# A change to a kernel

A Trainium2 kernel in raw Bass. Each change is traced through the code before it is run; then its result is given, and at the end why.

## The inputs

From the reference program:

~~~python
D_MODEL = 1024
BATCH = 1
SEQ = 512
DEPTH = 1
DEC_BATCH = 8
DEC_SEQ = 8
PAST_LEN = 1024
PAGE_SIZE = 128
N_META = 16
HEAD_DIM = 64
N_HEADS = D_MODEL // 128
N_KV = N_HEADS // 4
Q_PER_KV = N_HEADS // N_KV
WINDOW = 128
ATT_BLOCK = 128
GLA_HEADS = 4
GLA_DK = D_MODEL // 2
GLA_DV = D_MODEL
GLA_HK = GLA_DK // GLA_HEADS
GLA_HV = GLA_DV // GLA_HEADS
GLA_RANK = 16
GLA_TAU = 16.0
GLA_CHUNK = 64
N_GROUPS = 4
EXP_PER_GROUP = 8
N_EXPERTS = N_GROUPS * EXP_PER_GROUP
TOP_K = 2
D_EXPERT = D_MODEL // 4
DN_ALPHA = (2.0 * DEPTH) ** 0.25
DN_BETA = (8.0 * DEPTH) ** -0.25
EPS = 1e-5
IN_WIDTHS = (N_HEADS * HEAD_DIM, N_KV * HEAD_DIM, N_KV * HEAD_DIM, GLA_DK, GLA_DK, GLA_DV, GLA_RANK, GLA_DV, 2 * D_MODEL)
kernel_name = "hybrid_swa_gla_hmoe_decoder_step"
~~~

The reference program's inputs, by name, type and shape:

~~~text
x_prompt: float32 [1, 512, 1024]
x_sample: float32 [8, 8, 1024]
state_swa_k: float32 [1, 8, 128, 2, 64]
state_swa_v: float32 [1, 8, 128, 2, 64]
state_gla: float32 [1, 8, 4, 128, 256]
meta_tokens: float32 [16, 1024]
ln_emb_g: float32 [1024]
ln_emb_b: float32 [1024]
w_in: float32 [1, 1024, 5904]
b_gate: float32 [1, 2048]
attn_sink: float32 [1, 8]
w_alpha2: float32 [1, 16, 512]
b_alpha: float32 [1, 512]
gla_norm_g: float32 [1, 1024]
w_attn_br: float32 [1, 512, 1024]
w_gla_br: float32 [1, 1024, 1024]
w_out: float32 [1, 1024, 1024]
ln1_g: float32 [1, 1024]
ln1_b: float32 [1, 1024]
w_router_group: float32 [1, 1024, 4]
b_router_group: float32 [1, 4]
w_router_expert: float32 [1, 1024, 32]
b_router_expert: float32 [1, 32]
w_exp_gate: float32 [1, 32, 1024, 256]
w_exp_up: float32 [1, 32, 1024, 256]
w_exp_down: float32 [1, 32, 256, 1024]
ln2_g: float32 [1, 1024]
ln2_b: float32 [1, 1024]
~~~

## The kernel

This version passes the check below. Parts that the changes do not touch are left out, as marked.

~~~python
import concourse.bass as bass
from concourse import mybir
from contextlib import ExitStack
P = 128
D = 1024
KC = D // P
SEQ, NB_S, T_S, N_META = 512, 8, 8, 16
NS = NB_S * T_S
TQ = SEQ + NS
T = TQ + N_META
TILES = 5
ROWS = [P, P, P, P, NS]
# ... lines 13 to 17 left out
HEADS, N_KV, HD, WINDOW = 8, 2, 64, 128
GH, HK, HV = 4, 128, 256
CH = 64
NCH = SEQ // CH
RANK = 16
N_EXP, N_GRP, EPG, F = 32, 4, 8, 256
# ... lines 24 to 26 left out
MAX_PAIRS = 33
FIXED = 15
NSLOT = 3
# ... lines 30 to 36 stand in the diff
PLACE = [0, 1, 2, 4, 3, 5]
OUT_PLACE = [0, 1, 2, 3]
CONST = {}
_at = 0
for _n, _w in (("ident", 128), ("tri", 128), ("ones", 128), ("scan", T), ("bias", 2048), ("sbias", 272),
               ("cmask", 64), ("smask", 64), ("bmask", 8), ("i4", 4), ("i8", 8), ("i4v", 20), ("inval", 10), ("restart", 160), ("vals", 10), ("pid", 1), ("plow", 1), ("eid", 32), ("e31", 32),
               ("iota", COLS), ("place", 128)):
# ... lines 44 to 123 left out
def layout():
    at = {}
# ... lines 126 to 129 left out
        at[n] = top
        top += -(-w * 4 // 32) * 32
    at["end"] = top
    def inside(base, items):
        x = at[base]
        for n, w in items:
            at[n] = x
            x += -(-w * 4 // 32) * 32
        return x
# ... lines 139 to 144 left out
    at["hlo_ln"] = at["lng"]
    e1 = inside("R", [("qT", 4 * SEQ), ("qs", 4 * NS), ("kT", T), ("v", TILES * P), ("vm", P), ("vn", 8 * P), ("ktok", 2 * P), ("X", 0)])
    assert inside("X", [("dx", 2 * T), ("dt", 2 * T), ("den", 2 * T)]) <= top
    assert inside("X", [("S", 3 * 512), ("PT", 3 * 512), ("sbk", 8 * P), ("sbv", 8 * P), ("kbT", 8 * P), ("stat", 3 * 16)]) <= top
    assert inside("R", [("sgA", 4 * HQ), ("sgB", 4 * HQ), ("ya_hi", 4 * TQ)]) <= top
    assert inside("R", [("h1", TILES * D), ("h1T", 8 * TQ)]) <= top
    at["gaT"] = at["yaT"]
    inside("yaT", [("rs", 4 * TQ)])
    GU, DN, mid = KC * 512 * 4, 2 * D * 4, at["ring"] + 4 * 4 * SLOT
    for x, n in ((0, 0), (GU, 1), (3 * GU, 2)):
        at[f"wgu{n}"] = mid + x
    at["wd0"], at["wd1"], at["wd2"] = mid + 2 * GU, mid + 2 * GU + DN, mid + 4 * GU - DN
    at["wgu2"] = mid + 2 * GU + 2 * DN
    at["wd2"] = at["wgu2"] + GU
    assert at["wd2"] + DN <= at["yaT"]
# ... lines 160 to 170 stand in the diff
    at["Pv0"] = at["XT"] + 4 * KC * P
    assert at["XT"] >= at["rowhot"] and at["XT"] % 32 == 0 and at["rowhot"] + 4 * 10 * P <= at["const"] + 4 * CONST["cmask"][0]
    assert at["Pv0"] + 4 * D <= at["const"] + 4 * CONST["bmask"][0]
    return at
def decoder_kernel(nc, A, O):
    f32, i32 = mybir.dt.float32, mybir.dt.int32
    ALU, ACT, AX = mybir.AluOpType, mybir.ActivationFunctionType, mybir.AxisListType
    ORDER = job_order()
    INDEX = {k: n for n, (k, _) in enumerate(ORDER)}
# ... lines 180 to 187 left out
    AT = layout()
    ctx = ExitStack()
    with ctx:
        arena_base = -(-nc.sbuf_base // 32) * 32
        ctx.enter_context(nc.sbuf_tensor("arena", [P, AT["end"] // 4], f32))
        views = []
        def sb(name, shape, dt=f32):
            n = 1
            for x in shape[1:]:
                n *= x
            views.append(name)
            ap = nc.alloc_sbuf_tensor_at(f"{name}_{len(views)}", [P, n], dt, offset=arena_base + AT[name])[:, :]
            if len(shape) == 3:
                ap = ap.rearrange("p (a b) -> p a b", b=shape[2])
            if len(shape) == 4:
                ap = ap.rearrange("p (a b c) -> p a b c", b=shape[2], c=shape[3])
            return ap
        def rounded(name, shape):
            return sb(name, shape, f32r)
        def sem(name):
            return ctx.enter_context(nc.semaphore(name))
# ... lines 209 to 214 left out
        ident, tri, ones = cst("ident"), cst("tri"), cst("ones")
        bias = cst("bias").rearrange("p (h k c) -> p h k c", h=4, k=2)
        sbias = cst("sbias").rearrange("p (k c) -> p k c", k=2)
        lng, lnb = sb("lng", [P, D]), sb("lnb", [P, D])
# ... lines 219 to 232 left out
        yaT = sb("yaT", [P, 4, TQ])
# ... lines 234 to 239 left out
        S, PT = sb("S", [P, 3, 512]), sb("PT", [P, 3, 4 * P])
        sbk, sbv, kbT = sb("sbk", [P, 8, P]), sb("sbv", [P, 8, P]), sb("kbT", [P, 8, P])
        stat = sb("stat", [P, 3, 16])
        kem, am = sb("kem", [P, 2, 5, P]), sb("am", [P, 2, 4 * P + NS])
        Sp, s0, kes = sb("Sp", [P, 9, 256]), sb("s0", [P, 8, 256]), sb("kes", [P, 8, P])
        qz, junk = sb("qz", [P, 576]), sb("junk", [P, 256])
        sgA, sgB = sb("sgA", [P, 4, HQ]), sb("sgB", [P, 4, HQ])
        h1 = sb("h1", [P, TILES, D])
        mix_hi, mix_lo = rounded("gv", [P, 8, TQ]), rounded("osb", [P, 8, TQ])
        wo_hi = [rounded(n, [P, 2, SLOT]) for n in ("hT", "gq")]
# ... lines 250 to 253 left out
        rstd = small[:, 214:224]
        epsc = small[:, 224:226]
        wgu = [[sb(f"wgu{2 * n + a}", [P, 2, KC, F]) for a in range(2)] for n in range(NSLOT)]
# ... lines 257 to 270 stand in the diff
        def scratch(n):
            o = rs_off[0]
            rs_off[0] += n
            assert rs_off[0] <= 4 * TQ
            return rs_base[:, o:o + n]
        R = {}
        for n, w in (("lg", 5 * 36), ("gmax", 5), ("gt", 20), ("gmin", 5), ("goh", 20), ("eg", 20), ("gsum", 5),
                     ("pr", 160), ("ein", 40), ("m1", 5), ("t8", 40), ("mn", 5), ("oh1", 40), ("oh2", 40), ("m2", 5),
                     ("ex", 5), ("w1", 5), ("M12", 320), ("M", 160), ("cnt", 32), ("nt", 32), ("inc", 32), ("C", 160), ("V", 160),
                     ("t320", 320), ("e10", 10), ("p10", 10), ("slot", 10), ("pair", 10), ("val", 30),
                     ("hot", 10 * COLS), ("eg1", 1)):
            R[n] = scratch(w)
        psum = [ctx.enter_context(nc.psum_tensor(f"bank{n}", [P, 512], f32)) for n in range(NBANK)]
        last_bank = psum[NBANK - 1]
        def bank(key):
            return psum[INDEX[key] % NBANK]
# ... lines 287 to 297 left out
        ln_in = sem("ln_in")
# ... lines 299 to 325 left out
        dec_ready = sem("dec_ready")
        exp_ready = sem("exp_ready")
        qk_ready = sem("qk_ready")
# ... lines 329 to 335 stand in the diff
        s0_in = sem("s0_in")
        s0_out = sem("s0_out")
        sp_out = sem("sp_out")
# ... lines 339 to 351 left out
        hot_ready = sem("hot_ready")
# ... lines 353 to 355 left out
        wg_in = [sem(f"wg_in{n}") for n in range(NSLOT)]
        wg_in2 = [sem(f"wg_in2{n}") for n in range(NSLOT)]
        wd_in = [sem(f"wd_in{n}") for n in range(NSLOT)]
        gu_full = [sem(f"gu_full{n}") for n in range(NSLOT)]
        dn_full = [sem(f"dn_full{n}") for n in range(NSLOT)]
# ... lines 361 to 366 stand in the diff
        silu_done, act_done, at_done = sem("silu_done"), sem("act_done"), sem("at_done")
        w_ready = sem("w_ready")
        y_rows = sem("y_rows")
        out_done = sem("out_done")
# ... lines 371 to 377 stand in the diff
            eng.wait_ge(act_drained if DRAINER[key] == "A" else dve_drained, DRAINS[key])
        def wait_inputs(eng):
            for i in range(TILES):
# ... lines 381 to 414 left out
        def parts(n):
            w = RANK if n == "ga" else 256
            _, low, high = flat(n)
# ... lines 418 to 430 left out
        def y_place(g):
            return (g % NY, g // NY) if isinstance(g, int) else (FIXED % NY, g + (FIXED // NY - FIXED))
        def prev_place(g):
            return (g % NP, (g + 1) // NP) if isinstance(g, int) else (FIXED % NP, g + ((FIXED + 1) // NP - FIXED))
        def wait_previous(eng, g):
            n, k = prev_place(g)
            eng.wait_ge(prev_in[n], k * 16)
# ... lines 438 to 441 left out
        def wo_parts(x, kc):
            at, i, c = OUT_PLACE[2 * x + kc // 4], kc // 4, slice(kc % 4 * 512, kc % 4 * 512 + 512)
# ... lines 444 to 449 left out
        def _(sp):
# ... lines 451 to 455 left out
            sp.dma_start(const[:, 0:384], A["const"][:, 0:384]).then_inc(const_in, 16)
            sp.dma_start(vec, A["vec"]).then_inc(const_in, 16)
            for c, n in enumerate(CHUNKS):
                if c == 0:
                    sp.wait_ge(x_in[0], 16)
                    sp.dma_start(chunk("q0")[:, :, 0:P], A["w_q"].rearrange("(k p) n -> p k n", p=P)[:, :, 0:P])\
                      .then_inc(q_in, 16)
                    sp.wait_ge(x_in[2], 16)
                if c == 1:
                    wait_inputs(sp)
                if c >= RING:
                    wait_full(sp, LAST_USE[c - RING][1])
                for place, src in chunk_parts(n)[1]:
                    sp.dma_start(place, src).then_inc(wchunk[c % RING], 16)
                if n == "q1":
                    sp.dma_start(const[:, 384:CONST_W], A["const"][:, 384:CONST_W]).then_inc(tables_in, 16)
            wait_full(sp, ("gB", 7, 1))
            wo_half_in(0)
            wait_full(sp, ("bA", 7, 1))
            wo_half_in(1)
            def gate_up_part(e, n, a, part):
                kcs = slice(4 * part, 4 * part + 4)
                for half, w in enumerate(("w_exp_gate", "w_exp_up")):
                    src = A[w][0][e, :, :].rearrange("e (p k) f -> p (e k) f", p=P)[:, kcs, :]
                    sp.dma_start(wgu[n][a][:, half, kcs], src).then_inc((wg_in if part == 0 else wg_in2)[n], 16)
# ... lines 481 to 486 left out
            def expert(g, a):
                return slice(g + 16 * a, g + 16 * a + 1)
            wait_full(sp, ("bB", 7, 1))
            sp.wait_ge(h_back, 16 * TILES)
            gate_up_in(expert(0, 0), 0, 0)
            wait_full(sp, ("mix", 0, TILES - 1))
            gate_up_in(expert(0, 1), 0, 1)
            wait_full(sp, ("mix", 1, TILES - 1))
# ... lines 495 to 498 left out
            for a in range(2):
                down_in(expert(1, a), 1, a)
            wait_full(sp, ("rt", TILES - 1))
            sp.wait_ge(gathered[0], 16)
            gate_up_in(expert(2, 0), 2, 0)
            down_in(expert(2, 0), 2, 0)
            gate_up_in(expert(2, 1), 2, 1)
            down_in(expert(2, 1), 2, 1)
            def pair_gate_up_in(g, experts):
                n, k = use(g, NSLOT)
                sp.wait_ge(gu_full[n], k)
                for part in range(2):
                    for a in range(2):
                        gate_up_part(experts[a], n, a, part)
            def pair_down_in(g, experts):
                n, k = use(g, NSLOT)
# ... lines 515 to 522 stand in the diff
            sp.wait_ge(list_ready, 1)
            pairs = sp.value_load(lst[0:1, 128:129], min_val=FIXED + 1, max_val=MAX_PAIRS)
            with sp.Fori(FIXED, pairs) as g:
                both = [bass.ds(sp.value_load(lst[0:1, bass.ds(g * 2 + a, 1)], min_val=0, max_val=N_EXP - 1), 1)
# ... lines 527 to 533 stand in the diff
            wait_inputs(pool)
            pool.dma_start(w2[:, :], A["w_alpha2"][0]).then_inc(w2_in, 16)
            pool.dma_start(lng, A["ln_emb_g"].partition_broadcast(P)).then_inc(ln_in, 16)
            pool.dma_start(lnb, A["ln_emb_b"].partition_broadcast(P)).then_inc(ln_in, 16)
            for i in range(TILES):
                cols = slice(i * P, i * P + ROWS_ALL[i])
                pool.wait_ge(h_hi2, i + 1)
                pool.tensor_tensor(hT_lo[:, 4:8, cols], hx[:, 4:8, cols], hT_hi[:, 4:8, cols], ALU.subtract)\
# ... lines 542 to 549 left out
            pool.dma_start(y_d[0:SEQ, :], A["x_prompt"][0]).then_inc(y_set, 16)
            pool.dma_start(y_d[SEQ:TQ, :], A["x_sample"].rearrange("b t d -> (b t) d")).then_inc(y_set, 16)
            wait_job(pool, ("v", 4))
            pool.dma_start(vm[0:N_META, :], v[NS:NS + N_META, 4, :]).then_inc(rows_moved, 16)
# ... lines 554 to 582 left out
            pool.dma_start(lng, A["ln1_g"][0].partition_broadcast(P)).then_inc(ln_in, 16)
            pool.dma_start(lnb, A["ln1_b"][0].partition_broadcast(P)).then_inc(ln_in, 16)
# ... lines 585 to 590 left out
            pool.dma_start(lng, A["ln2_g"][0].partition_broadcast(P)).then_inc(ln_in, 16)
            pool.dma_start(lnb, A["ln2_b"][0].partition_broadcast(P)).then_inc(ln_in, 16)
# ... lines 593 to 595 left out
            def hold(g):
                if not isinstance(g, int):
                    pool.sem_inc(pool_held, 1)
            def gather(g, rows):
                n, _ = x_place(g)
                pool.indirect_dma_start(out=Xg[:, n, :], out_offset=None, in_=h1_d[:, :],
                                        in_offset=bass.IndirectOffsetOnAxis(ap=rows, axis=0),
                                        bounds_check=TQ - 1, oob_is_err=False).then_inc(gathered[n], 16)
            def send(g, rows):
                n, _ = y_place(g)
                pool.wait_ge(y_rows, g + 1)
                hold(g)
                pool.indirect_dma_start(out=y_d[:, :], out_offset=bass.IndirectOffsetOnAxis(ap=rows, axis=0),
                                        in_=Yt[:, n, :], in_offset=None,
                                        bounds_check=TQ - 1, oob_is_err=False).then_inc(y_sent[n], 16)
            def previous(g, rows):
                n, k = y_place(g - 1) if isinstance(g, int) else (FIXED % NY, g + (FIXED // NY - FIXED - 1))
                pool.wait_ge(y_sent[n], k * 16 + 16)
                hold(g)
                n, k = prev_place(g)
# ... lines 616 to 634 stand in the diff
                send(g, tbi[:, 1, g:g + 1])
                if g + NX <= FIXED:
                    gather(g + NX, tbi[:, 0, g + NX:g + NX + 1])
# ... lines 638 to 664 stand in the diff
        @block.scalar
        def _(act):
            chain = [0]
            def link(ins):
                chain[0] += 1
                ins.then_inc(act_chain, 1)
                act.wait_ge(act_chain, chain[0])
            for i in range(TILES):
                if i < 4:
                    act.dma_start(h[:, i, :], A["x_prompt"][0, i * P:i * P + P, :]).then_inc(x_in[i], 16)
                else:
                    act.dma_start(h[0:NS, i, :], A["x_sample"].rearrange("b t d -> (b t) d")).then_inc(x_in[i], 16)
                    act.dma_start(h[NS:NS + N_META, i, :], A["meta_tokens"]).then_inc(x_in[i], 16)
# ... lines 678 to 689 left out
            def squares(i):
                r = ROWS_ALL[i]
                link(act.activation(gq_flat[0:r, 0:D], h[0:r, i, :], ACT.Square, bias=mv[0:r, i, 0:1],
                                    accum_out=mv[0:r, i, 1:2]))
                act.wait_ge(eps_set, 1)
                act.activation(rstd[0:r, 5 + i:6 + i], mv[0:r, i, 1:2], ACT.Sqrt, scale=1.0 / D, bias=epsc[0:r, 0:1])\
                   .then_inc(ln_sum, 1)
# ... lines 697 to 700 left out
            src, _, dst = first_queries()
            act.activation(dst, src, ACT.Copy).then_inc(q_high, 1)
            act.wait_ge(const_in, 16 * 2)
            def high(n):
# ... lines 705 to 708 left out
                src, _, dst = flat(n) if k else second_queries()
# ... lines 710 to 761 left out
            def logs(pair):
                for g in pair:
# ... lines 764 to 766 left out
                    for x in range(2):
                        key = ("la", g, x)
                        wait_full(act, key)
                        act.activation(dx[:, b, x * HA:x * HA + HA], bank(key)[:, 0:HA], ACT.Identity,
                                       bias=vc("balpha")[:, g:g + 1]).then_inc(act_drained, 1)
# ... lines 772 to 778 left out
                for g in pair:
                    act.activation(dt_[:, g % 2, :], dt_[:, g % 2, :], ACT.Ln, bias=1.0).then_inc(log_ready, 1)
# ... lines 781 to 800 left out
            for u in range(n + 2):
                if u < n:
# ... lines 803 to 805 left out
                    if kind == "p":
                        lo = 0 if a else WINDOW - N_META
                        for kv in range(2):
                            pv = S[:, u % 3, kv * 256 + lo:kv * 256 + 256]
                            act.activation(pv, pv, ACT.Exp, bias=st[:, 2 + kv:3 + kv], accum_out=st[:, 6 + kv:7 + kv])
                        act.activation(st[:, 8:10], st[:, 4:6], ACT.Exp).then_inc(p_exp, 1)
                    else:
                        pv = S[:, u % 3, 0:136]
# ... lines 814 to 846 left out
            for g in range(GH):
# ... lines 848 to 861 left out
                for i in range(5):
# ... lines 863 to 866 left out
                    ins = act.activation(junk[0:r, :], osb[0:r, i, g * HV:g * HV + HV], ACT.Square,
                                         accum_out=ss[0:r, 4 * i + g:4 * i + g + 1])
# ... lines 869 to 881 left out
            act.activation(ya_hi, yaT, ACT.Copy).then_inc(ya_high, 1)
            for y in range(4):
                if y:
                    high(f"gatesB{y}")
                for name, dst, o in (("gA", sgA, 0), ("gB", sgB, 8)):
                    for n in range(4):
# ... lines 888 to 890 left out
                        drain((name, m, x), dst[:, n, :], bank((name, m, x))[:, 0:HQ], func=ACT.Sigmoid,
                              bias=vc("bgate")[:, o + m:o + m + 1])
# ... lines 893 to 931 left out
            def drain_xt(g):
                act.wait_ge(xt_full, g + 1)
                act.activation(XT[:, 0:4, :], psum[0][:, :].rearrange("p (k c) -> p k c", k=4), ACT.Copy)\
                   .then_inc(xt_act, 1)
                xv = Xg[:, x_place(g)[0], :]
                act.activation(xv, xv, ACT.Copy, scale=ALPHA / 2).then_inc(x_scaled, 1)
            def silu(g):
                n, k = use(g, NSLOT)
                act.wait_ge(gu_full[n], k + 1)
                if not isinstance(g, int) or g:
                    act.wait_ge(act_done, g)
                act.activation(sil, psum[2 + use(g, 2)[0]][:, 0:F], ACT.Silu).then_inc(silu_done, 1)
            def drain_at(g):
                act.wait_ge(at_full, g + 1)
# ... lines 946 to 961 stand in the diff
            for g in range(FIXED):
# ... lines 963 to 980 stand in the diff
            def link(ins):
                chain[0] += 1
                ins.then_inc(dve_chain, 1)
                dve.wait_ge(dve_chain, chain[0])
# ... lines 985 to 989 left out
            def normalise(n, buf, i, r):
                dve.wait_ge(ln_std, (i + 2) // 2 if n == 0 else 3 + i + 1)
                link(dve.reciprocal(rstd[0:r, i:i + 1], rstd[0:r, 5 + i:6 + i]))
                return dve.tensor_scalar(buf[0:r, i, :], buf[0:r, i, :], mv[0:r, i, 0:1], rstd[0:r, i:i + 1],
                                         ALU.subtract, ALU.mult)
# ... lines 995 to 1013 left out
            def low(n):
                dve.wait_ge(w_hi, CHUNKS.index(n) + 1)
                src, dst, high = flat(n) if n != "q0" else second_queries()
                dve.tensor_tensor(dst, src, high, ALU.subtract).then_inc(w_split, 1)
# ... lines 1018 to 1033 left out
            dve.tensor_tensor(dst, src, high, ALU.subtract).then_inc(q_split, 1)
# ... lines 1035 to 1073 left out
            def scale_rows(i):
                r = ROWS[i]
                link(dve.tensor_tensor(h[0:r, i, :], h[0:r, i, :], lng[0:r, :], ALU.mult))
                dve.tensor_tensor(h[0:r, i, :], h[0:r, i, :], lnb[0:r, :], ALU.add).then_inc(h_scaled, 1)
# ... lines 1078 to 1092 left out
            dve.wait_ge(ln_in, 32)
# ... lines 1094 to 1112 left out
            drain(("ktok", 1), ktok[0:NS, 1, :], bank(("ktok", 1))[0:NS, 0:P])
            low("gv3")
            n = len(UNITS)
            for u in range(n + 3):
                if u < n:
# ... lines 1118 to 1121 left out
                    if kind == "p":
                        lo = 0 if a else WINDOW - N_META
                        sv = S[:, u % 3, :].rearrange("p (k c) -> p k c", k=2)[:, :, lo:256]
                        dve.tensor_tensor(sv, bank(key)[:, :].rearrange("p (k c) -> p k c", k=2)[:, :, lo:256],
                                          bias[:, b, :, lo:256], ALU.add).then_inc(dve_drained, 1)
# ... lines 1127 to 1160 left out
                if 0 <= w < n:
                    kind, a, b = UNITS[w]
                    kv = b // 2 if kind == "p" else b
                    rows = slice(HD * kv, HD * kv + HD)
                    src = bank(("o", w))
                    if kind == "p":
                        hl = 2 * (b % 2)
                        drain(("o", w), yaT[rows, hl:hl + 2, a * P:a * P + P],
# ... lines 1169 to 1180 left out
            for g in range(GH):
# ... lines 1182 to 1188 left out
                dve.tensor_copy(qz[:, :].rearrange("p (b r) -> p b r", r=72)[:, :, 0:T_S],
                                gq[:, g, SEQ:TQ].rearrange("p (b t) -> p b t", t=T_S)).then_inc(kes_ready, 1)
# ... lines 1191 to 1254 left out
            for i in range(TILES):
                cols = slice(i * P, i * P + ROWS[i])
                dve.wait_ge(yg_high, i + 1)
                dve.tensor_tensor(yg_lo[:, :, cols], sg[:, :, cols], yg_hi[:, :, cols], ALU.subtract).then_inc(yg_split, 1)
            dve.wait_ge(ya_high, 1)
            dve.tensor_tensor(ya_lo, yaT, ya_hi, ALU.subtract).then_inc(ya_split, 1)
# ... lines 1261 to 1288 left out
            def mixed_low(i):
                cols = slice(i * P, i * P + ROWS[i])
                dve.wait_ge(mix_high, i + 1)
                dve.tensor_tensor(mix_lo[:, :, cols], mixT[:, :, cols], mix_hi[:, :, cols], ALU.subtract).then_inc(mix_split, 1)
# ... lines 1293 to 1299 left out
            dve.tensor_copy(R["val"][:, 0:10], cst("vals"))
            link(dve.memset(R["lg"], 0.0))
            dve.wait_ge(h_back, 16 * TILES)
            dve.wait_ge(ln_in, 64)
# ... lines 1304 to 1319 left out
            for i in range(TILES):
# ... lines 1321 to 1339 left out
                dve.tensor_tensor(h1[0:r, i, :], h1[0:r, i, :], lnb[0:r, :], ALU.add).then_inc(h1_ready, 1)
            logits(4)
            wait_job(dve, ("rt", 4))
# ... lines 1343 to 1367 left out
            dve.tensor_tensor(R["ex"], R["m2"], R["m1"], ALU.subtract).then_inc(rt_exp_in, 1)
# ... lines 1369 to 1382 left out
            link(dve.tensor_tensor(R["e10"], R["e10"], cst("inval"), ALU.add))
            key = ("cnt",)
            wait_full(dve, key)
            dve.tensor_scalar(R["cnt"], bank(key)[:, 0:32], 1.0, 0.5, ALU.max, ALU.subtract).then_inc(dve_drained, 1)
# ... lines 1387 to 1402 left out
            link(dve.tensor_tensor(R["slot"], R["p10"], R["e10"], ALU.add))
            link(dve.tensor_scalar(R["pair"], R["slot"], 63.5, 1.0 / P, ALU.subtract, ALU.mult))
            link(dve.tensor_scalar(R["pair"], R["pair"], ROUND, ROUND, ALU.add, ALU.subtract))
            link(dve.scalar_tensor_tensor(R["p10"], R["pair"], -float(P), R["slot"], ALU.mult, ALU.add))
            def ten(ap, n):
                return ap.rearrange("p (c n) -> p c n", n=1).broadcast_to([P, ap.shape[1], n])
# ... lines 1409 to 1423 stand in the diff
                   .then_inc(hot_ready, 1)
            dve.wait_ge(rt_exp, 1)
            link(dve.tensor_reduce(R["gsum"], v3("eg", 4), AX.X, ALU.add))
            link(dve.tensor_scalar(R["w1"], R["ex"], 1.0, None, ALU.add))
# ... lines 1428 to 1434 stand in the diff
            key = ("tbl",)
            wait_full(dve, key)
            dve.tensor_scalar(tbi[:, 0:2, :].rearrange("p c g -> p (c g)"), bank(key)[:, 0:2 * COLS], float(PAD_ROW), None,
# ... lines 1438 to 1443 stand in the diff
            dve.tensor_copy(tbi[:, 2, :], second)
            link(dve.tensor_scalar(prompt, second, float(SEQ), float(2 * PAD_ROW), ALU.is_lt, ALU.mult))
            dve.scalar_tensor_tensor(tbi[:, 3, :], second, -float(SEQ), prompt, ALU.add, ALU.add).then_inc(finish_ready, 1)
            link(dve.tensor_scalar(lst[0:1, 128:129], R["inc"][0:1, 31:32], float(FIXED + 1), None, ALU.add))
            key = ("tbw",)
            wait_full(dve, key)
            dve.tensor_copy(tbw[:, :], last_bank[:, 0:COLS])
            dve.tensor_copy(lst[0:1, 0:128], last_bank[0:1, P:2 * P]).then_inc(dve_drained, 1)
            wait_job(dve, key)
            dve.sem_inc(list_ready, 1)
            def drain_xt(g):
                dve.wait_ge(xt_full, g + 1)
                dve.tensor_copy(XT[:, 4:8, :], psum[1][:, :].rearrange("p (k c) -> p k c", k=4)).then_inc(xt_dve, 1)
            def gate(g):
                dve.wait_ge(silu_done, g + 1)
                if not isinstance(g, int) or g:
                    dve.wait_ge(at_full, g)
                dve.tensor_tensor(act_, psum[2 + use(g, 2)[0]][:, F:2 * F], sil, ALU.mult).then_inc(act_done, 1)
            def scaled(g, weight):
                n, k = use(g, NSLOT)
                xv, yv = Xg[:, x_place(g)[0], :], Yt[:, y_place(g)[0], :]
                dve.wait_ge(x_scaled, g + 1)
                wait_y_free(dve, g)
                dve.wait_ge(dn_half, g + 1)
                dve.scalar_tensor_tensor(yv[:, 0:512], psum[5][:, :], weight, xv[:, 0:512], ALU.mult, ALU.add)
# ... lines 1469 to 1491 stand in the diff
            dve.wait_ge(ln_in, 96)
            for n in range(NP):
                dve.memset(Pv[n], 0.0)
# ... lines 1495 to 1519 stand in the diff
                n = INDEX[key]
                if n >= NBANK:
                    wait_job(pe, ORDER[n - NBANK][0])
# ... lines 1523 to 1617 left out
            def scores(u):
                kind, a, b = UNITS[u]
                bk = open_bank(("s", u))
                if kind == "p":
                    rows = slice(HD * (b // 2), HD * (b // 2) + HD)
# ... lines 1623 to 1654 left out
            def values(u):
# ... lines 1656 to 1659 left out
                rows = bk[HD * kv:HD * kv + HD, :]
# ... lines 1661 to 1696 left out
            for g in range(GH):
# ... lines 1698 to 1712 left out
                for c in range(-1, NCH):
# ... lines 1714 to 1723 left out
                    if n >= 0:
                        _, t, x = beside_states(g)[n]
# ... lines 1726 to 1816 left out
            for i in range(TILES + 1):
# ... lines 1818 to 1823 left out
                if i:
# ... lines 1825 to 1830 left out
                    for x in range(2):
                        bk = open_bank(("h1T", j, x))
                        for k in range(4):
# ... lines 1834 to 1859 stand in the diff
                if not isinstance(g, int) or g:
                    pe.wait_ge(xt_act, g)
                    pe.wait_ge(xt_dve, g)
                for k in range(KC):
                    ins = pe.transpose(psum[k // 4][:, k % 4 * P:k % 4 * P + P], Xg[:, m, k:D:KC], ident)
                ins.then_inc(xt_full, 1)
            def gate_up(g):
                n, k = use(g, NSLOT)
# ... lines 1868 to 1871 left out
                for kc in range(KC):
                    if kc == KC // 2:
                        pe.wait_ge(wg_in2[n], k * 64 + 64)
                    for a in range(2):
# ... lines 1876 to 1881 stand in the diff
                for k in range(2):
                    ins = pe.transpose(psum[4][:, k * P:k * P + P], act_[:, k:F:2], ident)
                ins.then_inc(at_full, 1)
            def down(g):
                n, k = use(g, NSLOT)
                pe.wait_ge(at_done, g + 1)
                pe.wait_ge(wd_in[n], k * 32 + 32)
                if not isinstance(g, int) or g:
                    pe.wait_ge(y_rows, g)
                for half in range(2):
                    for kc in range(2):
                        for a in range(2):
                            t = slice(64 * a, 64 * a + 64)
                            ins = pe.matmul(psum[5 + half][t, :], aT[:, kc, t], wd[n][a][:, kc, 512 * half:512 * half + 512],
                                            start=(kc == 0), stop=(kc == 1))
# ... lines 1897 to 1899 left out
            turn_x(0)
            gate_up(0)
            turn_x(1)
            for g in range(FIXED):
# ... lines 1904 to 1919 stand in the diff
    def put(n, a):
        o, w = CONST[n]
        c[:, o:o + w] = np.asarray(a, np.float32).reshape(a.shape[0], -1) if a.shape[0] == P else a
    p = np.arange(P)
    put("ident", np.eye(P))
# ... lines 1925 to 1927 left out
    scan[0:SEQ:CH] = 0
    scan[SEQ:TQ:T_S] = 0
# ... lines 1930 to 1957 left out
    at = np.arange(64)
# ... lines 1959 to 2006 left out
~~~

## The check

Each version is built for the chip and then run in the instruction-level simulator with its race detector on. The run must end, and the outputs must be finite and agree with the reference within bounds. A version can fail by a data race, a semaphore race, a deadlock, NaN or inf, wrong values, a read of memory that it has not written, or a refusal by the build. The simulator fills memory that was never written with NaN and refuses most reads of bytes that still belong to an earlier tile.

## Change 1, to the kernel above

~~~diff
--- before.py
+++ after.py
@@ -30,7 +30,7 @@
 COLS = MAX_PAIRS + 1
 NX, NY, NP = 4, 1, 2
 ROUND = 12582912.0
-PAD_ROW = 4096
+PAD_ROW = 2048
 NBANK = 8
 RING = 4
 SLOT = KC * 256
@@ -160,11 +160,13 @@
     at["wgu3"], at["wd3"], at["wd4"] = at["ring"], at["ring"] + GU, at["ring"] + GU + DN
     assert at["wd4"] + DN <= mid
     at["wgu4"], at["onepair"] = at["osb"], at["osb"] + GU
+    at["Ut1"] = at["onepair"]
+    assert at["Ut1"] + 4 * D <= at["R"]
     assert at["onepair"] + 4 * 10 * 3 * COLS <= at["R"]
     inside("h1", [("Xg", NX * D), ("Yt", NY * D)])
     at["wgu5"], at["wd5"] = at["h1T"], at["h1T"] + GU
     assert at["wd5"] + DN <= top
-    inside("yaT", [("sil", F), ("act", F), ("aT", F), ("Ut", D)])
+    inside("yaT", [("sil", F), ("act", F), ("aT", F), ("Ut0", D)])
     at["rowhot"] = at["const"] + 4 * CONST["bias"][0]
     at["Pv1"] = at["const"] + 4 * CONST["tri"][0]
     at["XT"] = at["Pv1"] + 4 * D
@@ -257,14 +259,15 @@
         wd = [[sb(f"wd{2 * n + a}", [P, 2, D]) for a in range(2)] for n in range(NSLOT)]
         Xg, XT, Yt = sb("Xg", [P, NX, D]), sb("XT", [P, KC, P]), sb("Yt", [P, NY, D])
         sil, act_, aT = sb("sil", [P, F]), sb("act", [P, F]), sb("aT", [P, 2, P])
-        rowhot, onepair = sb("rowhot", [P, 10, P]), sb("onepair", [P, 10, 3, COLS])
+        rowhot, onepair = rounded("rowhot", [P, 10, P]), rounded("onepair", [P, 10, 3, COLS])
+        w_high = ctx.enter_context(nc.sbuf_tensor("w_high", [P, 10], f32r))
         tbi = ctx.enter_context(nc.sbuf_tensor("tbi", [P, 4, COLS], i32))
         tbw = ctx.enter_context(nc.sbuf_tensor("tbw", [P, COLS], f32))
         w2 = ctx.enter_context(nc.sbuf_tensor("w2", [RANK, GH * HK], f32))
-        Pv, Ut = [sb(f"Pv{n}", [P, D]) for n in range(NP)], sb("Ut", [P, D])
+        Pv, Ut = [sb(f"Pv{n}", [P, D]) for n in range(NP)], [sb(f"Ut{n}", [P, D]) for n in range(2)]
         z_stat = small[:, 204:212]
         lst = ctx.enter_context(nc.sbuf_tensor("lst", [1, 132], i32))
-        idx = ctx.enter_context(nc.sbuf_tensor("idx", [P, 4, 2], i32))
+        idx = ctx.enter_context(nc.sbuf_tensor("idx", [P, 4, 3], i32))
         wsel = ctx.enter_context(nc.sbuf_tensor("wsel", [P, 1], f32))
         rs_off = [0]
         rs_base = sb("rs", [P, 4 * TQ])
@@ -329,7 +332,7 @@
         state_in = sem("state_in")
         rows_moved = sem("rows_moved")
         y_set = sem("y_set")
-        all_stored = sem("all_stored")
+        all_stored, stored = sem("all_stored"), sem("stored")
         max_ready = sem("max_ready")
         p_exp = sem("p_exp")
         p_norm = sem("p_norm")
@@ -361,6 +364,7 @@
         gathered = [sem(f"gathered{n}") for n in range(NX)]
         y_sent = [sem(f"y_sent{n}") for n in range(NY)]
         idx_ready = sem("idx_ready")
+        gu_half = sem("gu_half")
         x_scaled, dn_half = sem("x_scaled"), sem("dn_half")
         xt_full, at_full = sem("xt_full"), sem("at_full")
         xt_act, xt_dve = sem("xt_act"), sem("xt_dve")
@@ -371,7 +375,8 @@
         finish_ready = sem("finish_ready")
         prev_in = [sem(f"prev_in{n}") for n in range(NP)]
         z_sum, z_step, z_sq, z_ready, u_done = sem("z_sum"), sem("z_step"), sem("z_sq"), sem("z_ready"), sem("u_done")
-        z_added, z_rstd, rows_out = sem("z_added"), sem("z_rstd"), sem("rows_out")
+        pv_moved, act_held = sem("pv_moved"), sem("act_held")
+        z_added, z_rstd, rows_out = sem("z_added"), sem("z_rstd"), [sem("rows_out0"), sem("rows_out1")]
         OUTS = [0]
         block = ctx.enter_context(nc.Block())
         def wait_job(eng, key):
@@ -515,8 +520,13 @@
                 sp.wait_ge(dn_full[n], k)
                 for a in range(2):
                     down_in(experts[a], n, a)
+            for part in range(2):
+                sp.wait_ge(gu_full[0] if part else gu_half, 1)
+                for a in range(2):
+                    gate_up_part(expert(NSLOT, a), 0, a, part)
             for g in range(NSLOT, FIXED):
-                pair_gate_up_in(g, [expert(g, a) for a in range(2)])
+                if g > NSLOT:
+                    pair_gate_up_in(g, [expert(g, a) for a in range(2)])
                 if g > NSLOT:
                     pair_down_in(g - 1, [expert(g - 1, a) for a in range(2)])
             pair_down_in(FIXED - 1, [expert(FIXED - 1, a) for a in range(2)])
@@ -527,7 +537,9 @@
                         for a in range(2)]
                 pair_gate_up_in(g, both)
                 pair_down_in(g, both)
-            sp.wait_ge(rows_out, pairs * 32)
+                sp.wait_ge(rows_out[0], g * 32 + (32 * ((FIXED - 1) // 2 + 1) - 32 * FIXED))
+                sp.sem_inc(stored, 1)
+            sp.wait_ge(rows_out[1], 32 * ((FIXED - 1) // 2 + 1))
             sp.sem_inc(all_stored, 1)
         @block.gpsimd
         def _(pool):
@@ -616,19 +628,17 @@
                 pool.indirect_dma_start(out=Pv[n], out_offset=None, in_=y_d[:, :],
                                         in_offset=bass.IndirectOffsetOnAxis(ap=rows, axis=0),
                                         bounds_check=TQ - 1, oob_is_err=False).then_inc(prev_in[n], 16)
-            def finish(g, prompt, sample):
-                if not isinstance(g, int) or g:
-                    pool.wait_ge(z_ready, g)
-                    hold(g)
-                    rows = Ut
+            def finish(after, rows, prompt, sample, n):
+                if rows is lng:
+                    pool.wait_ge(ln_in, 96)
                 else:
-                    pool.wait_ge(ln_in, 96)
-                    rows = lng
+                    pool.wait_ge(z_ready, after)
+                    hold(after)
                 pool.indirect_dma_start(out=O[0][0], out_offset=bass.IndirectOffsetOnAxis(ap=prompt, axis=0), in_=rows,
-                                        in_offset=None, bounds_check=SEQ - 1, oob_is_err=False).then_inc(rows_out, 16)
+                                        in_offset=None, bounds_check=SEQ - 1, oob_is_err=False).then_inc(rows_out[n], 16)
                 pool.indirect_dma_start(out=O[1].rearrange("b t d -> (b t) d"),
                                         out_offset=bass.IndirectOffsetOnAxis(ap=sample, axis=0), in_=rows,
-                                        in_offset=None, bounds_check=NS - 1, oob_is_err=False).then_inc(rows_out, 16)
+                                        in_offset=None, bounds_check=NS - 1, oob_is_err=False).then_inc(rows_out[n], 16)
             for g in range(NX):
                 gather(g, tbi[:, 0, g:g + 1])
             for g in range(FIXED):
@@ -638,27 +648,27 @@
                 if g == 0:
                     pool.wait_ge(finish_ready, 1)
                 if g:
-                    finish(g - 1, tbi[:, 2, g - 1:g], tbi[:, 3, g - 1:g])
+                    finish(g, Ut[(g - 1) % 2] if g > 1 else lng, tbi[:, 2, g - 1:g], tbi[:, 3, g - 1:g], (g - 1) % 2)
                 if g + 1 < FIXED:
                     previous(g + 1, tbi[:, 2, g + 1:g + 2])
-            finish(FIXED - 1, tbi[:, 2, FIXED - 1:FIXED], tbi[:, 3, FIXED - 1:FIXED])
             pairs = pool.value_load(lst[0:1, 128:129], min_val=FIXED + 1, max_val=MAX_PAIRS)
             with pool.Fori(FIXED, pairs) as g:
                 n, k = x_place(g)
                 pool.wait_ge(gathered[n], k * 16 + 16)
                 wait_y_free(pool, g)
                 hold(g)
-                pool.wait_ge(rows_out, g * 32)
+                pool.wait_ge(rows_out[0], g * 32 + (32 * ((FIXED - 1) // 2) - 32 * FIXED))
                 hold(g)
-                pool.tensor_copy(idx[:, :, :], tbi[:, :, bass.ds(g, 2)]).then_inc(idx_ready, 1)
+                pool.wait_ge(pv_moved, g)
+                hold(g)
+                pool.tensor_copy(idx[:, :, :], tbi[:, :, bass.ds(g - 1, 3)]).then_inc(idx_ready, 1)
                 pool.wait_ge(idx_ready, g + (1 - FIXED))
                 hold(g)
-                previous(g, idx[:, 2, 0:1])
-                send(g, idx[:, 1, 0:1])
-                gather(g + 1, idx[:, 0, 1:2])
-                finish(g, idx[:, 2, 0:1], idx[:, 3, 0:1])
-                wait_previous(pool, g)
-                hold(g)
+                previous(g, idx[:, 2, 1:2])
+                finish(g, Ut[0], idx[:, 2, 0:1], idx[:, 3, 0:1], 0)
+                send(g, idx[:, 1, 1:2])
+                gather(g + 1, idx[:, 0, 2:3])
+            finish(pairs, Ut[1], idx[:, 2, 1:2], idx[:, 3, 1:2], 1)
             pool.wait_ge(out_done, 16 * OUTS[0])
             pool.wait_ge(sp_out, 16 * GH)
             pool.wait_ge(s0_out, 16 * GH)
@@ -946,16 +956,19 @@
                 act.activation(aT, psum[4][:, 0:F].rearrange("p (k c) -> p k c", k=2), ACT.Copy).then_inc(at_done, 1)
             def step(ins, g, n):
                 ins.then_inc(z_step, 1)
-                act.wait_ge(z_step, 5 * g - 5 + n)
-            def squares(g):
+                act.wait_ge(z_step, g * 5 + n)
+            def squares(g, pv):
                 step(act.activation(epsc[:, 1:2], epsc[:, 0:1], ACT.Sqrt), g, 1)
                 act.wait_ge(z_sum, g)
                 for x in range(2):
-                    step(act.activation(last_bank[:, :], Pv[prev_place(g)[0]][:, 512 * x:512 * x + 512], ACT.Square, bias=z_stat[:, 0:1],
+                    step(act.activation(last_bank[:, :], pv[:, 512 * x:512 * x + 512], ACT.Square, bias=z_stat[:, 0:1],
                                         accum_out=z_stat[:, 1 + x:2 + x]), g, 2 + x)
                 step(act.activation(z_stat[:, 4:5], z_stat[:, 1:2], ACT.Identity, scale=1.0 / D, bias=epsc[:, 0:1]), g, 4)
                 act.activation(z_stat[:, 5:6], z_stat[:, 2:3], ACT.Sqrt, scale=1.0 / D, bias=z_stat[:, 4:5]).then_inc(z_sq, 1)
                 step(act.activation(epsc[:, 1:2], epsc[:, 0:1], ACT.Silu), g, 5)
+                act.sem_inc(act_held, 1)
+            act.sem_inc(z_step, 10)
+            act.sem_inc(z_sq, 1)
             drain_xt(0)
             silu(0)
             drain_xt(1)
@@ -963,18 +976,18 @@
                 if g + 1 < FIXED:
                     silu(g + 1)
                 drain_at(g)
-                if g + 2 <= FIXED:
+                if g + 2 < FIXED:
                     drain_xt(g + 2)
                 if g > 1:
-                    squares(g - 1)
-            squares(FIXED - 1)
+                    squares(g, Pv[prev_place(g - 1)[0]])
             act.wait_ge(list_ready, 1)
             pairs = act.value_load(lst[0:1, 128:129], min_val=FIXED + 1, max_val=MAX_PAIRS)
             with act.Fori(FIXED, pairs) as g:
+                drain_xt(g)
                 silu(g)
                 drain_at(g)
-                squares(g)
-                drain_xt(g + 1)
+                squares(g, Pv[0])
+            squares(pairs, Pv[0])
         @block.vector
         def _(dve):
             chain = [0]
@@ -1409,15 +1422,15 @@
             hot = R["hot"].rearrange("p (c n) -> p c n", n=COLS)
             link(dve.tensor_tensor(hot, cst("iota").rearrange("p (c n) -> p c n", c=1)
                                    .broadcast_to([P, 10, COLS]), ten(R["pair"], COLS), ALU.is_equal))
-            def pair_values(n):
-                return dve.tensor_tensor(onepair[:, :, n, :], hot, ten(R["val"][:, 10 * n:10 * n + 10], COLS), ALU.mult)
-            pair_values(0).then_inc(hot_ready, 1)
+            def pair_values(n, m):
+                return dve.tensor_tensor(onepair[:, :, n, :], hot, ten(R["val"][:, 10 * m:10 * m + 10], COLS), ALU.mult)
+            pair_values(0, 0).then_inc(hot_ready, 1)
             for k in range(2):
                 ins = dve.tensor_tensor(R["e10"][:, 5 * k:5 * k + 5], R["pair"][:, 5 * k:5 * k + 5],
                                         R["pair"][:, 5 - 5 * k:10 - 5 * k], ALU.is_lt)
             link(ins)
             link(dve.tensor_tensor(R["val"][:, 10:20], R["val"][:, 0:10], R["e10"], ALU.mult))
-            pair_values(1).then_inc(hot_ready, 1)
+            pair_values(1, 1).then_inc(hot_ready, 1)
             for n in range(2):
                 dve.tensor_tensor(rowhot[:, 5 * n:5 * n + 5, :], cst("place").rearrange("p (c n) -> p c n", c=1)
                                   .broadcast_to([P, 5, P]), ten(R["p10"][:, 5 * n:5 * n + 5], P), ALU.is_equal)\
@@ -1428,7 +1441,9 @@
             link(dve.tensor_tensor(R["w1"], R["w1"], R["gsum"], ALU.mult))
             link(dve.reciprocal(R["val"][:, 20:25], R["w1"]))
             link(dve.tensor_tensor(R["val"][:, 25:30], R["val"][:, 20:25], R["ex"], ALU.mult))
-            pair_values(2).then_inc(hot_ready, 1)
+            link(dve.tensor_copy(w_high[:, :], R["val"][:, 20:30]))
+            link(dve.tensor_tensor(R["e10"], R["val"][:, 20:30], w_high[:, :], ALU.subtract))
+            pair_values(2, 2).then_inc(hot_ready, 1)
             link(dve.tensor_scalar(R["cnt"], R["inc"], cst("pid"), None, ALU.is_le))
             link(dve.tensor_reduce(R["eg1"], R["cnt"], AX.X, ALU.add))
             dve.tensor_scalar(R["eg1"], R["eg1"], cst("plow"), float(N_EXP - 1), ALU.add, ALU.min).then_inc(ids_ready, 1)
@@ -1438,6 +1453,8 @@
                               ALU.add).then_inc(tb_ready, 1)
             rows, second, prompt = (R["t320"][:, a * COLS:b * COLS] for a, b in ((0, 2), (2, 3), (3, 4)))
             link(dve.tensor_copy(rows, bank(key)[:, 0:2 * COLS]))
+            link(dve.tensor_copy(R["val"][:, 0:10], R["e10"]))
+            pair_values(0, 0).then_inc(hot_ready, 1)
             dve.wait_ge(tb_ready, 1)
             dve.sem_inc(dve_drained, 1)
             link(dve.scalar_tensor_tensor(second, rows[:, 0:COLS], float(PAD_ROW), rows[:, COLS:2 * COLS], ALU.add, ALU.subtract))
@@ -1469,23 +1486,23 @@
                 dve.wait_ge(dn_full[n], k + 1)
                 dve.scalar_tensor_tensor(yv[:, 512:D], psum[6][:, :], weight, xv[:, 512:D], ALU.mult, ALU.add)\
                    .then_inc(y_rows, 1)
-            def added(g):
-                pv = Pv[prev_place(g)[0]]
-                wait_previous(dve, g)
-                dve.wait_ge(y_rows, g + 1)
-                dve.scalar_tensor_tensor(pv, pv, 1.0, Yt[:, y_place(g)[0], :], ALU.mult, ALU.add, accum_out=z_stat[:, 3:4])\
+            def added(g, pv):
+                dve.wait_ge(y_rows, g)
+                dve.scalar_tensor_tensor(pv, pv, 1.0, Yt[:, 0, :], ALU.mult, ALU.add, accum_out=z_stat[:, 3:4])\
                    .then_inc(z_added, 1)
                 dve.wait_ge(z_added, g)
                 dve.tensor_scalar(z_stat[:, 0:1], z_stat[:, 3:4], -1.0 / D, None, ALU.mult).then_inc(z_sum, 1)
-            def normal(g):
-                dve.wait_ge(rows_out, g * 32)
+            def normal(g, pv, rows):
                 dve.wait_ge(z_sum, g)
-                dve.scalar_tensor_tensor(Ut, Pv[prev_place(g)[0]], z_stat[:, 0:1], lng, ALU.add, ALU.mult).then_inc(u_done, 1)
+                dve.scalar_tensor_tensor(rows, pv, z_stat[:, 0:1], lng, ALU.add, ALU.mult).then_inc(u_done, 1)
                 dve.wait_ge(z_sq, g)
                 dve.reciprocal(z_stat[:, 6:7], z_stat[:, 5:6]).then_inc(z_rstd, 1)
                 dve.wait_ge(z_rstd, g)
                 dve.wait_ge(u_done, g)
-                dve.scalar_tensor_tensor(Ut, Ut, z_stat[:, 6:7], lnb, ALU.mult, ALU.add).then_inc(z_ready, 1)
+                dve.scalar_tensor_tensor(rows, rows, z_stat[:, 6:7], lnb, ALU.mult, ALU.add).then_inc(z_ready, 1)
+            for bumped in (z_added, z_sum, u_done, z_rstd, z_ready):
+                dve.sem_inc(bumped, 1)
+            dve.sem_inc(pv_moved, FIXED)
             drain_xt(0)
             gate(0)
             drain_xt(1)
@@ -1495,25 +1512,36 @@
             for g in range(FIXED):
                 if g + 1 < FIXED:
                     gate(g + 1)
-                if g + 2 <= FIXED:
+                if g + 2 < FIXED:
                     drain_xt(g + 2)
+                pv = Pv[prev_place(g - 1)[0]]
                 if g > 1:
-                    added(g - 1)
+                    wait_previous(dve, g - 1)
+                    added(g, pv)
                 scaled(g, tbw[:, g:g + 1])
                 if g > 1:
-                    normal(g - 1)
-            added(FIXED - 1)
-            normal(FIXED - 1)
+                    if g > 3:
+                        dve.wait_ge(rows_out[(g - 1) % 2], 32 * ((g - 1) // 2))
+                    normal(g, pv, Ut[(g - 1) % 2])
             pairs = dve.value_load(lst[0:1, 128:129], min_val=FIXED + 1, max_val=MAX_PAIRS)
             with dve.Fori(FIXED, pairs) as g:
+                drain_xt(g)
                 dve.wait_ge(y_rows, g)
                 dve.tensor_copy(wsel[:, 0:1], tbw[:, bass.ds(g, 1)]).then_inc(w_ready, 1)
                 gate(g)
                 dve.wait_ge(w_ready, g + (1 - FIXED))
+                wait_previous(dve, FIXED - 1)
+                dve.wait_ge(pv_moved, g)
+                added(g, Pv[0])
+                dve.wait_ge(rows_out[0], g * 32 + (32 * ((FIXED - 1) // 2) - 32 * FIXED))
+                normal(g, Pv[0], Ut[0])
+                wait_previous(dve, g)
+                dve.tensor_copy(Pv[0], Pv[1]).then_inc(pv_moved, 1)
                 scaled(g, wsel[:, 0:1])
-                added(g)
-                normal(g)
-                drain_xt(g + 1)
+            dve.wait_ge(pv_moved, pairs)
+            added(pairs, Pv[0])
+            dve.wait_ge(rows_out[1], 32 * ((FIXED - 1) // 2))
+            normal(pairs, Pv[0], Ut[1])
         @block.tensor
         def _(pe):
             def open_bank(key):
@@ -1834,26 +1862,36 @@
                             c = (4 * x + k) * P
                             ins = pe.transpose(bk[:, k * P:k * P + r], h1[0:r, j, c:c + P], ident[0:r, 0:r])
                         full(ins)
+            def run_on(n):
+                wait_job(pe, ("rt", TILES - 2))
+                for _ in range(n):
+                    pe.matmul(bank(("rt", TILES - 2))[:, 0:P], ident, ident, start=True, stop=True)
             router_job(TILES - 1)
+            run_on(24)
             pe.wait_ge(mask_ready, 1)
             by_expert = R["C"].rearrange("p (e i) -> p e i", i=TILES)
             full(pe.matmul(open_bank(("cnt",))[:, 0:32], ones, by_expert[:, :, TILES - 1], start=True, stop=True))
             bk = open_bank(("pos",))
             pe.matmul(bk[:, 0:160], tri, R["M"], start=True, stop=False)
             full(pe.matmul(bk[:, 0:160], ones, R["C"], start=False, stop=True))
+            run_on(16)
             bk = open_bank(("tbl",))
             for c in range(10):
                 pe.wait_ge(hot_ready, 3 if c < 5 else 4)
                 ins = pe.matmul(bk[:, 0:2 * COLS], rowhot[:, c, :], onepair[:, c, 0:2].rearrange("p n g -> p (n g)"),
                                 start=(c == 0), stop=(c == 9))
             full(ins)
-            pe.wait_ge(hot_ready, 5)
             wait_job(pe, ("pos",))
             for c in range(10):
-                pe.matmul(last_bank[:, 0:COLS], rowhot[:, c, :], onepair[:, c, 2], start=(c == 0), stop=(c == 9))
+                pe.wait_ge(hot_ready, 5)
+                pe.matmul(last_bank[:, 0:COLS], rowhot[:, c, :], onepair[:, c, 2], start=(c == 0), stop=False)
+            for c in range(10):
+                pe.wait_ge(hot_ready, 6)
+                pe.matmul(last_bank[:, 0:COLS], rowhot[:, c, :], onepair[:, c, 0], start=False, stop=(c == 9))
             pe.wait_ge(ids_ready, 1)
             full(pe.matmul(last_bank[0:1, P:2 * P], R["eg1"], ident, start=True, stop=True))
             wait_job(pe, ("tbl",))
+            run_on(12)
             def turn_x(g):
                 m, k = x_place(g)
                 pe.wait_ge(gathered[m], k * 16 + 16)
@@ -1876,6 +1914,8 @@
                         t = slice(64 * a, 64 * a + 64)
                         ins = pe.matmul(bk[t, :].rearrange("p (h f) -> p h f", h=2), XT[:, kc, t], wgu[n][a][:, :, kc, :],
                                         start=(kc == 0), stop=(kc == KC - 1))
+                    if isinstance(g, int) and g == 0 and kc == KC // 2 - 1:
+                        ins.then_inc(gu_half, 1)
                 ins.then_inc(gu_full[n], 1)
             def turn_a(g):
                 pe.wait_ge(act_done, g + 1)
@@ -1904,16 +1944,16 @@
                 if g + 1 < FIXED:
                     gate_up(g + 1)
                 turn_a(g)
-                if g + 2 <= FIXED:
+                if g + 2 < FIXED:
                     turn_x(g + 2)
                 down(g)
             pe.wait_ge(list_ready, 1)
             pairs = pe.value_load(lst[0:1, 128:129], min_val=FIXED + 1, max_val=MAX_PAIRS)
             with pe.Fori(FIXED, pairs) as g:
+                turn_x(g)
                 gate_up(g)
                 turn_a(g)
                 down(g)
-                turn_x(g + 1)
 def constants():
     import numpy as np
     c = np.zeros((P, CONST_W), np.float32)
~~~

### Trace

1. Inventory, in diff order.
- `PAD_ROW` becomes 2048.
- `Ut1` is laid over `onepair`, and `Ut` becomes two buffers.
- `rowhot` and `onepair` become f32r, and `w_high` is new.
- `idx` gets three columns.
- New semaphores are `stored`, `gu_half`, `pv_moved`, `act_held` and a split `rows_out`.
- SP refills slot 0 by halves and waits for stores inside its loop.
- Pool's `finish` is one pair behind.
- ACT and DVE counts are rebased by initial `sem_inc`s.
- The router weights are built as high plus low through `pair_values(n, m)`.
- DVE copies `Pv[1]` to `Pv[0]` in the loop.
- PE gets `run_on`, a second weight pass and `gu_half`.
- `turn_x(g)` and `drain_xt(g)` move to the head of the dynamic loops.

2. Index values. Does 2048 still push unused rows out of bounds? An empty slot gives 0 + 2048, above TQ-1 = 575. A pair holding a token's first use gives second = (r-2048)+2048-(r-2048) = 2048, also outside. For the sample table, a prompt token gives r-512+4096, above NS-1 = 63, and an empty slot gives 1536. All magnitudes are at most 2048, so they need no more mantissa than before. The contents of `vals` are built in left-out lines.

3. Weights. `w_high` rounds `val[20:30]`, and `e10` takes the remainder, linked. Plane 2 is the high part (`hot_ready` 5). Plane 0 is rewritten with the low part (6). Could that overwrite plane 0 while the `tbl` matmuls read it? `wait_full(dve, key)` for `tbl` precedes it, so those reads are done. PE waits for 6 only after `tbl` is marked full, so there is no cycle. The counts are 1, 2, 3 and 4 (rowhot), 5, 6. The accumulation starts at c == 0 of the high pass and stops at the last low pass, a single group. The later `eg1` matmul with start clears only written-bits, not data, as the Trainium skill's PSUM page says, so columns 0:34 survive.

4. Overlaps. `onepair` is 4*10*3*34 = 4080 bytes and `Ut1` is 4096, asserted below `R`. `Ut1` is first written by `normal(2, ..)`, after DVE waited on `("tbw",)`, which PE signals after every `onepair` read. `Pv1` and `XT` overlap `rowhot`. The memset of `Pv` also follows that wait, and `XT` is written after `xt_full`, so both are ordered.

5. `run_on` writes `bank(("rt", 3))[:, 0:P]`. It waits for that job's drain first. Its exact bank depends on left-out order lines; the printed waits (`tbl` before banks 0 and 1, `pos` before `last_bank`) fit bank 2. The next PE writes there are queued later, and matmuls start and complete in program order. `ident` lies before `tri`, outside `Pv1`.

6. `gu_half`. The increment is on the last matmul with kc == 3 of g == 0. SP then writes `kcs` 0..3 of slot 0. Have all matmuls of kc 0..3 finished? Completion is in program order, and a semaphore on the matmul itself signals completion, so yes. Part 1 waits `gu_full[0]` ≥ 1. `wg_in2` for expert 3 is raised only after PE passed its wait of 64. The static loop skips g = 3 for gate/up and at g = 4 loads down weights for 3, as before.

7. Rebased counts. `z_step` starts at 10. `squares(2)` makes 11 and waits 5*2+1 = 11, and its last step makes 15. `z_sq`, `z_sum`, `z_added`, `u_done`, `z_rstd` and `z_ready` start at 1, and trip 2 brings each to 2. Middle trip 8 handles pair 7 and reaches 8. After the loop, `squares(pairs)` and `normal(pairs)` wait for exactly the number of pairs.

8. `rows_out` in fixed trips. Pairs 0, 2, .., 12 use semaphore 0 (7 finishes, 224); pairs 1, .., 13 use semaphore 1 (224). At g = 3 `Ut[0]` is fresh. At g = 4 `Ut[1]` waits 32, the finish of pair 1. At g = 5 `Ut[0]` waits 64, pairs 0 and 2. At g = 14 `Ut[1]` waits 192, pairs 1 to 11. Each target is the full total issued at that point, so partial DMA increments cannot satisfy it early.

9. Dynamic trips. At g = 15 pool waits 32*15+224-480 = 224. SP waits 480+256-480 = 256 after the finish of pair 14. At g = 16 pool waits 256 before finishing again. After the loop semaphore 1 goes to 256 and SP waits for 256.

10. Reuse of `idx`. Before the next copy, the previous DMA is covered by `pv_moved`, the finish by `rows_out[0]`, the send by `wait_y_free(pool, g)`, and the gather by `gathered[n]`. The columns are g-1..g+1, at most 33 with 34 available. At exit `idx[:, 2, 1:2]` is pair pairs-1, which is what `finish(pairs, ..)` needs.

11. `Pv`. At g = 15 pair 14 is in `Pv[0]`: `wait_previous(dve, 14)` needs 112, seven loads of 16. `previous(15)` goes to `Pv[1]`, whose pair 13 is finished since pool passed `z_ready` ≥ 14. `pv_moved` starts at 15 and becomes 16 after the copy, so the next load waits. Can the copy overtake ACT's read of `Pv[0]`? `normal` waits `z_sq` first. The wait before the copy is 16*(15-7) = 128, the eighth slot-1 load. The final `wait_ge(pv_moved, pairs)` matches 15 plus the trips.

12. `Yt` has one slot. `added(g)` reads pair g-1 and waits for `z_added` before `scaled(g)` overwrites it. The send of g-1 is covered by `wait_y_free`.

13. Is there a cycle in the dynamic trip? DVE's `added` follows `gate`. ACT's `squares` follows `drain_at`, which needs only PE's `turn_a`. `normal` then releases pool's `finish(g)`. The copy needs `previous(g)`, which pool issued before `finish`. `scaled` comes next and releases `send`. SP waits on the finish only after loading g. The circle does not close.

14. Moved `turn_x`. Pair 15 was gathered at pool trip 11, and slot 3 needs 64 (pairs 3, 7, 11, 15). `gather(g+1)` comes after `send(g)` waited for `y_rows`, hence after all readers of `Xg[3]`. The last gather now has no consumer; it writes only `Xg[3]`, whose readers are done, and no output uses it.

15. Weighing. No step yields a fault. The riskiest new access is the copy `Pv[0]` from `Pv[1]`, between ACT's squares and pool's next load. It is closed by `dve.wait_ge(z_sq, g)` and `pool.wait_ge(pv_moved, g)`. Residual risk lies in left-out bank order, in the `vals` constants and in builder rules for f32r. The forecast is a pass.

Verdict before the run: it passes the check (chance of passing: 77 in 100).

### Result

The version passed the check. It also gave the right result on a Trainium2 chip.

## Why change 1 passed

A near version failed with a semaphore race:

~~~text
SemaphoreRace: DVE (I-3484) waits for semaphore $224 rows_out >= 32, which can be met by Pool (I-622) (incremented it to 16), Pool (I-625) (incremented it to 32) and also by Pool (I-629) (incremented it to 48), Pool (I-632) (incremented it to 64): on hardware the wait may pass after either.
~~~

From that version to this one (the hunks that bear on the fault; 2 others are left out):

~~~diff
--- before.py
+++ after.py
@@ -376,6 +376,6 @@
         prev_in = [sem(f"prev_in{n}") for n in range(NP)]
         z_sum, z_step, z_sq, z_ready, u_done = sem("z_sum"), sem("z_step"), sem("z_sq"), sem("z_ready"), sem("u_done")
-        pv_moved = sem("pv_moved")
-        z_added, z_rstd, rows_out = sem("z_added"), sem("z_rstd"), sem("rows_out")
+        pv_moved, act_held = sem("pv_moved"), sem("act_held")
+        z_added, z_rstd, rows_out = sem("z_added"), sem("z_rstd"), [sem("rows_out0"), sem("rows_out1")]
         OUTS = [0]
         block = ctx.enter_context(nc.Block())
@@ -538,5 +538,7 @@
                 pair_gate_up_in(g, both)
                 pair_down_in(g, both)
-            sp.wait_ge(rows_out, pairs * 32 + 32)
+                sp.wait_ge(rows_out[0], g * 32 + (32 * ((FIXED - 1) // 2 + 1) - 32 * FIXED))
+                sp.sem_inc(stored, 1)
+            sp.wait_ge(rows_out[1], 32 * ((FIXED - 1) // 2 + 1))
             sp.sem_inc(all_stored, 1)
         @block.gpsimd
@@ -627,5 +629,5 @@
                                         in_offset=bass.IndirectOffsetOnAxis(ap=rows, axis=0),
                                         bounds_check=TQ - 1, oob_is_err=False).then_inc(prev_in[n], 16)
-            def finish(after, rows, prompt, sample):
+            def finish(after, rows, prompt, sample, n):
                 if rows is lng:
                     pool.wait_ge(ln_in, 96)
@@ -634,8 +636,8 @@
                     hold(after)
                 pool.indirect_dma_start(out=O[0][0], out_offset=bass.IndirectOffsetOnAxis(ap=prompt, axis=0), in_=rows,
-                                        in_offset=None, bounds_check=SEQ - 1, oob_is_err=False).then_inc(rows_out, 16)
+                                        in_offset=None, bounds_check=SEQ - 1, oob_is_err=False).then_inc(rows_out[n], 16)
                 pool.indirect_dma_start(out=O[1].rearrange("b t d -> (b t) d"),
                                         out_offset=bass.IndirectOffsetOnAxis(ap=sample, axis=0), in_=rows,
-                                        in_offset=None, bounds_check=NS - 1, oob_is_err=False).then_inc(rows_out, 16)
+                                        in_offset=None, bounds_check=NS - 1, oob_is_err=False).then_inc(rows_out[n], 16)
             for g in range(NX):
                 gather(g, tbi[:, 0, g:g + 1])
@@ -646,6 +648,6 @@
                 if g == 0:
                     pool.wait_ge(finish_ready, 1)
-                for _ in range(2 if g == 1 else 1 if g else 0):
-                    finish(g, Ut[(g - 1) % 2] if g > 1 else lng, tbi[:, 2, g - 1:g], tbi[:, 3, g - 1:g])
+                if g:
+                    finish(g, Ut[(g - 1) % 2] if g > 1 else lng, tbi[:, 2, g - 1:g], tbi[:, 3, g - 1:g], (g - 1) % 2)
                 if g + 1 < FIXED:
                     previous(g + 1, tbi[:, 2, g + 1:g + 2])
@@ -656,5 +658,5 @@
                 wait_y_free(pool, g)
                 hold(g)
-                pool.wait_ge(rows_out, g * 32)
+                pool.wait_ge(rows_out[0], g * 32 + (32 * ((FIXED - 1) // 2) - 32 * FIXED))
                 hold(g)
                 pool.wait_ge(pv_moved, g)
@@ -664,8 +666,8 @@
                 hold(g)
                 previous(g, idx[:, 2, 1:2])
-                finish(g, Ut[0], idx[:, 2, 0:1], idx[:, 3, 0:1])
+                finish(g, Ut[0], idx[:, 2, 0:1], idx[:, 3, 0:1], 0)
                 send(g, idx[:, 1, 1:2])
                 gather(g + 1, idx[:, 0, 2:3])
-            finish(pairs, Ut[1], idx[:, 2, 1:2], idx[:, 3, 1:2])
+            finish(pairs, Ut[1], idx[:, 2, 1:2], idx[:, 3, 1:2], 1)
             pool.wait_ge(out_done, 16 * OUTS[0])
             pool.wait_ge(sp_out, 16 * GH)
@@ -1518,5 +1521,6 @@
                 scaled(g, tbw[:, g:g + 1])
                 if g > 1:
-                    dve.wait_ge(rows_out, 32 * (g - 1))
+                    if g > 3:
+                        dve.wait_ge(rows_out[(g - 1) % 2], 32 * ((g - 1) // 2))
                     normal(g, pv, Ut[(g - 1) % 2])
             pairs = dve.value_load(lst[0:1, 128:129], min_val=FIXED + 1, max_val=MAX_PAIRS)
@@ -1530,5 +1534,5 @@
                 dve.wait_ge(pv_moved, g)
                 added(g, Pv[0])
-                dve.wait_ge(rows_out, g * 32)
+                dve.wait_ge(rows_out[0], g * 32 + (32 * ((FIXED - 1) // 2) - 32 * FIXED))
                 normal(g, Pv[0], Ut[0])
                 wait_previous(dve, g)
@@ -1537,5 +1541,5 @@
             dve.wait_ge(pv_moved, pairs)
             added(pairs, Pv[0])
-            dve.wait_ge(rows_out, 32 * FIXED)
+            dve.wait_ge(rows_out[1], 32 * ((FIXED - 1) // 2))
             normal(pairs, Pv[0], Ut[1])
         @block.tensor
~~~

The easiest place to break is the reuse of `Ut`, because two output stores may be in flight. Each `Ut` buffer has its own semaphore, and every wait asks for all that has been issued on it. At g = 4 `Ut[1]` waits `rows_out[1]` ≥ 32, which is pair 1's two DMAs. Pair 3's `finish` cannot raise it early, since `pool.wait_ge(z_ready, after)` needs `normal(4)`, which stands behind that wait. At g = 5 `rows_out[0]` needs 64, pairs 0 and 2. In the dynamic loop each new finish waits for the previous one in the same way.

The near version had one `rows_out` and ran `finish` twice at g == 1. Both calls took the `lng` branch, without a `z_ready` wait. Four DMAs, 64 in all, could be in flight while DVE waited `32 * (g - 1)` = 32 at g = 2. No other DVE wait on `rows_out` asks for 32, so these are the message's four Pool instructions.

At that wait `Ut[1]` was still unused.

The deciding rule is the message's: different increments can meet the wait. The Trainium skill's DMA page agrees: engines finish independently, and DMAs sharing a semaphore can fill each other's count.

The trace in hindsight. Right, and steps 8 and 9 decided it: their targets 32, 64, 192, 224 and 256 recount correctly. Step 8 leaves unsaid what keeps a later finish back, the `z_ready` wait.

Step 2 is false in "All magnitudes are at most 2048": its own sample index r-512+4096 runs from 3584 to 4095 for prompt rows. That is harmless, because these values are computed on DVE after the table matmul and stay exact in fp32.

Step 5 inferred bank 2 from waits around left-out order lines, step 2 left `vals` open, and step 14 used `x_place`, whose definition is not printed. The pass, on the chip too, settles the doubts about f32r build rules, `vals` and the bank.

To carry over. When output buffers alternate and their stores overlap, check for each wait on a DMA semaphore that every DMA on it which the wait does not count is ordered after that wait, or after the increments that the wait counts; one semaphore per buffer makes this possible.
